# A change to a kernel

A Trainium2 kernel in raw Bass. Each change is traced through the code before it is run; then its result is given, and at the end why.

## The inputs

From the reference program:

~~~python
D_MODEL = 1024
BATCH = 1
SEQ = 512
DEPTH = 2
HEAD_DIM = 64
MIX_WIDTH = D_MODEL
A_HEADS = 4
DIFF_QK_DIM = HEAD_DIM // 2
DIFF_V_DIM = HEAD_DIM
B_HEADS = 6
C_HEADS = 6
DILATED_PATTERNS = ((128, 1), (512, 4), (2048, 16))
Q_BLOCK = 128
ROPE_THETA = 10000.0
D_FF = 2816
CONV_WIDTH = 3
NORM_EPS = 1e-6
SUBLN_EPS = 1e-5
FORGET_BIAS_INIT = 4.0
A_Q = A_HEADS * 2 * DIFF_QK_DIM
A_K = A_HEADS * 2 * DIFF_QK_DIM
A_V = A_HEADS * DIFF_V_DIM
B_W = B_HEADS * HEAD_DIM
C_W = C_HEADS * HEAD_DIM
IN_COLS = A_Q + A_K + A_V + 3 * B_W + 3 * C_W + C_HEADS
DEPTH_2 = 1
CHUNK = 64
N_MEM = 256
D_MIX = D_MODEL
D_RNN = D_MIX // 2
D_ATT = D_MIX - D_RNN
N_RNN_BLOCKS = 8
RNN_BLOCK = D_RNN // N_RNN_BLOCKS
CONV_WIDTH_2 = 4
RG_LRU_C = 8.0
N_ATT_HEADS = 8
ATT_HEAD_DIM = D_ATT // N_ATT_HEADS
LEFT_CHUNKS = 8
BAND = (LEFT_CHUNKS + 1) * CHUNK
REL_CLIP = 128
N_XHEADS = 4
XHEAD_DIM = D_MODEL // N_XHEADS
N_GROUPS = 4
EXPERTS_PER_GROUP = 8
N_EXPERTS = N_GROUPS * EXPERTS_PER_GROUP
def setup_inputs(seed=0):
    out = dict(first_inputs(seed))
    for name, value in second_inputs(seed + 1).items():
        if name != "x":
            out[name + "_2"] = value
    return out
def setup_inputs(seed=0):
    import zlib
    import numpy as np
    out = dict(_drawn_inputs(seed))
    spreads = {}
    factors = {'g_attn': 3.802,
     'subln_g': 3.404,
     'g_mlp': 3.593,
     'conv_b': 3.867,
     'rnn_ba_2': 8.0,
     'rnn_bx_2': 4.858,
     'gn_att_w_2': 3.18,
     'ln2_w_2': 8.0,
     'mem_norm_w_2': 8.0,
     'router_group_b_2': 64.0,
     'router_expert_b_2': 38.352,
     'final_norm_w_2': 7.772,
     'ln3_w_2': 8.0}
    for name, (base, spread) in spreads.items():
        noise = np.random.default_rng([zlib.crc32(name.encode()), seed]).standard_normal(out[name].shape)
        drawn = base * np.exp(spread * noise) if base else spread * noise
        out[name] = jnp.asarray(drawn.astype(out[name].dtype))
    for name, factor in factors.items():
        out[name] = (out[name] * factor).astype(out[name].dtype)
    return out
~~~

## The kernel

This version passes the check below. Parts that the changes do not touch are left out, as marked.

~~~python
import math
from contextlib import ExitStack
import numpy as np
import concourse.bass as bass
from concourse import mybir
P = 128
T = 512
NT = T // P
D = 1024
KD = D // P
DEPTH = 2
HD = 64
A_HEADS, B_HEADS, C_HEADS = 4, 6, 6
HEADS = A_HEADS + B_HEADS + C_HEADS
PAIRS = HEADS // 2
# ... lines 16 to 19 left out
QUARTER = 256
RING = 5
NEG = -1.0e30
NORM_EPS, SUBLN_EPS, EPS2 = 1e-6, 1e-5, 1e-6
D_RNN = 512
CT = D_RNN // P
W_CONV2 = 4
HEADS2 = 8
XHEADS, XDIM = 4, 256
NMEM = 256
# ... lines 30 to 34 left out
SUB = 64
# ... lines 36 to 40 left out
SPARE = {q: n for n, q in enumerate(q for q in range(TURNS) if TURN[q] is None)}
COLUMN = [EXPERTS + len(SPARE) * (b // TURNS) + SPARE[b % TURNS] if TURN[b % TURNS] is None else 8 * (b // TURNS) + TURN[b % TURNS] for b in range(BLOCKS)]
IN_SLOTS, OUT_SLOTS, UP_SLOTS, DOWN_SLOTS = 12, 4, FH, (FH + 1) // 2
SLOTS = IN_SLOTS + OUT_SLOTS + 2 * (UP_SLOTS + DOWN_SLOTS)
assert SLOTS == 50 and SLOTS % RING == 0
HALVES = [2] * (IN_SLOTS + OUT_SLOTS) + ([2] * (UP_SLOTS + DOWN_SLOTS - 1) + [0]) * 2
CUM = [sum(HALVES[:i]) for i in range(SLOTS + 1)]
# ... lines 48 to 53 stand in the diff
MOD_BLOCKS = 6 * D // MOD_COLS
MOD_CHUNKS = MOD_BLOCKS * KD
# ... lines 56 to 76 left out
E_LN1, E_CW, E_CB, E_BA, E_BX, E_LAM, E_GR, E_GA, E_LN2, E_MEM, E_LN3, E_FIN = 0, 8, 24, 28, 32, 36, 40, 44, 48, 56, 64, 72
# ... lines 78 to 80 left out
K_ID, K_ON, K_OD, K_OR, K_BO, K_RA, K_RB, K_TRI = (6 * T + P * i for i in range(8))
K_SEL = K_TRI + P
# ... lines 83 to 102 left out
def tiles_before(jobs):
    return [sum(1 if job[0] == "A" else 2 for job in jobs[:i]) for i in range(len(jobs) + 1)]
JOBS = jobs_of_layer()
# ... lines 106 to 108 left out
UNITS = 2 * len(JOBS)
PTILES = tiles_before(JOBS)[-1]
JOBS2 = [("D", pair, 2 * pair, qb) for pair in range(HEADS2 // 2) for qb in range(NT)]
# ... lines 112 to 119 left out
PIECE = KD * QUARTER // 2
CH_ATT = sum(3 if job[0] == "A" else 1 for job in JOBS)
CH_LAYER = 4 + CH_NORM + CH_ROPE * len(ROPE) + N_LOGSIG + CH_ATT + CH_MLP * FT
def build(nc, a):
    with ExitStack() as ctx:
        def sb(name, shape, dt=F32):
            return ctx.enter_context(nc.sbuf_tensor(name, shape, dt))
        def sem(name):
            return ctx.enter_context(nc.semaphore(name))
        shared = {"hT": [P, KD, T], "arena": [P, 26624], "S": [P, NS, T], "tmp": [P, 6 * T], "kc": [P, NK]}
        with ExitStack() as twins:
            hT_r, arena_r, S_r, tmp_r, kc_r = [twins.enter_context(nc.sbuf_tensor(n + "_r", shape, F32R)) for n, shape in shared.items()]
        hT, arena, S, tmp, kc = [sb(n, shape) for n, shape in shared.items()]
# ... lines 133 to 141 left out
        h_lo = arena_r[:, 22528:26624].rearrange("p (k t) -> p k t", k=KD)
# ... lines 143 to 148 left out
        onesR, blk64 = kc[:, K_OR:K_OR + P], kc[:, K_BO:K_BO + P]
        toep = sb("toep", [P, 2, T])
        sq = tmp[:, 0:2 * T].rearrange("p (b t) -> p b t", b=2)
        hn = tmp[:, 2 * T:4 * T].rearrange("p (b t) -> p b t", b=2)
        raw, t1 = sq, hn
        rot = tmp[:, 4 * T:6 * T].rearrange("p (b t) -> p b t", b=2)
# ... lines 155 to 159 left out
        std = sb("std", [P, T])
        rs = sb("rs", [P, T])
        pcall = sb("pcall", [P, DEPTH, NCOL])
        pc = sb("pc", [P, NCOL])
        pc2 = sb("pc2", [P, NPRM2 + 16])
# ... lines 165 to 174 left out
        epsc = sb("epsc", [P, 3])
# ... lines 176 to 194 left out
        blkM = sb("blkM", [P, EXPERTS], I32)
        psum = ctx.enter_context(nc.psum_tensor("bank", [P, 8, 512], F32))
# ... lines 197 to 203 stand in the diff
        xr = S
        xc = qk[:, 0:CT, :]
        r_gate = [hn[:, 0, :], hn[:, 1, :], rot[:, 0, :], rot[:, 1, :]]
        i_gate = [S[:, c, :] for c in range(CT)]
        h_rec = [gpad[:, 0, 0:T], gpad[:, 1, 0:T]]
        xq = qk[:, 0:8, :]
        xk = big[:, 8 * T:12 * T].rearrange("p (k m) -> p k m", k=KD)
# ... lines 211 to 216 stand in the diff
        row_ids, block_ids = kc[:, K_RA:K_RA + P], kc[:, K_RB:K_RB + BLOCKS]
        ering = arena[:, 0:24576].rearrange("p (r c) -> p r c", r=6)
# ... lines 219 to 223 left out
        xtok = [S[:, 2 * t:2 * t + 2, :].rearrange("p a t -> p (a t)") if t < 2 else tmp[:, 2 * T + (t - 2) * D:2 * T + (t - 1) * D] for t in range(NT)]
# ... lines 225 to 281 left out
                eng.wait_ge(s["tiles_done"], tiles(l, CUM[i + 1]))
            else:
                eng.wait_ge(s["down_done"], l * 2 * KD + (2 * KD + (KD if i < SLOTS - 1 else 2 * KD)))
        def w_slot(memory, i, piece):
            at = (i % RING) * 2 * PIECE + piece * PIECE
            return memory[:, at:at + PIECE]
        def proj_lo(memory, i, piece):
            at = (i % PROJ_RING) * 2 * PIECE + piece * PIECE
            return memory[:, at:at + PIECE]
        def proj_hi(i, piece):
            at = (PROJ_RING + i % 2) * 2 * PIECE + piece * PIECE
# ... lines 293 to 297 left out
        def pieces2(i):
            return pieces(DEPTH, 0) + 2 * i
        def next_layer(l):
            return nc.s_assert_within(l + 1, 1, DEPTH - 1, skip_runtime_bounds_check_because="the branch is taken for l < DEPTH - 1 only")
        def tiles(l, n):
            return l * TILES + TILES + n
        block = ctx.enter_context(nc.Block())
        @block.sync
        def _(sp):
# ... lines 307 to 335 left out
                    sp.wait_ge(s["tiles_done"], base(TILES, CUM[j + 1]))
                else:
                    sp.wait_ge(s["down_done"], base(2 * KD, KD if j < SLOTS - 1 else 2 * KD))
            def load(p, dst, src):
                n, w = dst.shape[1:]
                for h in range(2):
                    at = (slice(0, P), slice(h * n // 2, (h + 1) * n // 2)) if n > 1 else (slice(0, P), slice(0, 1), slice(h * w // 2, (h + 1) * w // 2))
# ... lines 343 to 386 left out
                        sp.wait_ge(s["tiles_done"], tiles(l, 2))
# ... lines 388 to 411 left out
            for m, w in enumerate(("rnn_wa_2", "rnn_wx_2")):
# ... lines 413 to 416 left out
            sp.dma_start(gcol[:, :], a["ln3_cols"]).then_inc(s["router_in"], 16)
            sp.dma_start(rb[:, :], bass.AP(a["router_b"].tensor, 0, [[0, P], [1, NR]])).then_inc(s["router_in"], 16)
# ... lines 419 to 425 stand in the diff
                        slot_free(DEPTH, i)
                    else:
                        sp.wait_ge(s["tiles_done"], tiles(DEPTH, 2 * (i - PROJ_RING) + 2))
                    load(i % PROJ_RING, wring[:, i % PROJ_RING, :, :], w[:, :, c * QUARTER:(c + 1) * QUARTER])
# ... lines 430 to 460 left out
            sp.wait_ge(s["tiles_done"], tiles(DEPTH, 2 * SLOTS2))
# ... lines 462 to 483 left out
        def _(pe):
            mm = nc.tensor.matmul
            pe.sem_inc(s["tiles_done"], TILES)
# ... lines 487 to 500 left out
            def keep_busy(b, n, width=T):
                for _ in range(n):
                    mm(b[:, 0:width], onesD, one6[:, 0:width], start=True, stop=True)
# ... lines 504 to 535 left out
            def proj_mm(b, i, k, j, lo, start, stop):
                at = (k % 4) * QUARTER + j * P
# ... lines 538 to 553 left out
                            ins.then_inc(s["tiles_done"], 1)
            def proj_token(b, i, j, lo, between=None):
                for t in range(2):
# ... lines 557 to 559 left out
                    for k in range(KD):
                        at = (k % 4) * QUARTER
# ... lines 562 to 569 left out
            def mem_feature(b, i, j):
                for k in range(KD):
                    at = (k % 4) * QUARTER + j * P
                    w_h, w_l = proj_hi(i, k // 4)[:, at:at + P], proj_lo(arena_r, i, k // 4)[:, at:at + P]
                    mm(b[:, 0:NMEM], w_h, mem_part(mem_hi, k), start=k == 0, stop=False)
                    mm(b[:, 0:NMEM], w_h, mem_part(mem_lo, k), start=False, stop=False)
                    ins = mm(b[:, 0:NMEM], w_l, mem_part(mem_hi, k), start=False, stop=k == KD - 1)
                return ins
            def mem_token(b, i, t):
                for k in range(KD):
                    at = (k % 4) * QUARTER
                    w_h, w_l = proj_hi(i, k // 4)[:, at:at + QUARTER], proj_lo(arena_r, i, k // 4)[:, at:at + QUARTER]
                    x_h, x_l = mem_part(mem_hi, k, t * P, t * P + P), mem_part(mem_lo, k, t * P, t * P + P)
                    mm(b[:, 0:QUARTER], x_h, w_h, start=k == 0, stop=False)
                    mm(b[:, 0:QUARTER], x_l, w_h, start=False, stop=False)
                    ins = mm(b[:, 0:QUARTER], x_h, w_l, start=False, stop=k == KD - 1)
                return ins
            def normed_lo(k):
# ... lines 588 to 599 left out
            def attention(jobs, U, N, J, Q, scores, lows=None, copied=None, beside=None):
                n = len(jobs)
                tile0 = tiles_before(jobs)
                for j in range(n + LAG + 1):
                    if j < n:
                        if j >= 2:
                            pe.wait_ge(s["max_ready"], U + 2 * (j - 1))
                        scores(jobs[j], [bank[(2 * j + m) % NS] for m in range(2)])
                    if beside is not None:
                        beside(j)
                    if LAG <= j < n + LAG:
                        jj = j - LAG
                        if jj == 0 and copied is not None:
                            pe.wait_ge(s["o_copied"], copied)
                        for tile in range(tile0[jj], tile0[jj + 1]):
                            u = 2 * jj + tile - tile0[jj]
                            pe.wait_ge(s["p_ready"], N + (tile + 1))
                            if tile >= 2:
                                pe.wait_ge(s["pt_ready"], N + (tile - 1))
                            for kb in range(jobs[jj][3] + 1):
                                ins = nc.tensor.transpose(bank[4 + tile % 2][:, kb * P:(kb + 1) * P], probs(u)[:, kb * P:(kb + 1) * P], ident)
                            ins.then_inc(s["t_done"], 1)
                    if j >= LAG + 1:
                        jj = j - LAG - 1
                        _, _, g, qb = jobs[jj]
                        pe.wait_ge(s["pt_ready"], N + tile0[jj + 1])
                        if qb == 0 and g >= 4:
                            pe.wait_ge(s["o_copied"], Q + (g // 2 - 1))
                            if lows is not None and g >= 8:
                                pe.wait_ge(s["o_low"], lows + (g // 2 - 3))
                        for kb in range(qb + 1):
                            for tile in range(tile0[jj + 1] - 2, tile0[jj + 1]):
                                head = g + tile - (tile0[jj + 1] - 2)
                                ins = mm(bank[6 + g // 2 % 2][HD * (head % 2):HD * (head % 2) + HD, qb * P:(qb + 1) * P], v[:, kb, head * HD:(head + 1) * HD],
                                         turned(tile)[:, kb * P:(kb + 1) * P], start=kb == 0, stop=kb == qb)
                        ins.then_inc(s["pv_done"], 1)
            def layer_scores(job, banks):
# ... lines 637 to 644 left out
                if kind == "C":
                    for m in range(2):
                        at = K_SEL + (2 * h + m) * P
# ... lines 648 to 681 left out
            with pe.Fori(0, DEPTH) as l:
# ... lines 683 to 685 left out
                for h in range(2 * IN_SLOTS + 1):
                    if h < 2 * IN_SLOTS:
# ... lines 688 to 692 left out
                        if h == 0:
                            def arrived(k):
# ... lines 695 to 699 left out
                            half(bank[h % 2], i, j, normed_lo, lambda: [early(l, n) for n in early_slots(h, 0)]).then_inc(s["tiles_done"], 1)
# ... lines 701 to 744 left out
                    ins.then_inc(s["tiles_done"], 1)
# ... lines 746 to 750 left out
                    proj_half(bank[d % 2], i, j, normed_lo).then_inc(s["tiles_done"], 1)
# ... lines 752 to 763 left out
                for hh in range(2):
# ... lines 765 to 777 left out
                                ins.then_inc(s["tiles_done"], 1)
                        i += 1
                    for c in range(DOWN_SLOTS):
                        pe.wait_ge(s["lo_ready"], pieces(l, i + 1))
                        both = range(min(2, FH - 2 * c))
                        parts = [(j, d0, d0 + 4) for d0 in (0, 4) for j in both] if c == 0 else [(j, 0, KD) for j in both]
                        for j, d0, d1 in parts:
# ... lines 785 to 793 left out
                            if f < FH - 1 and d1 == KD:
                                ins.then_inc(s["tiles_done"], 1)
                        i += 1
            L = DEPTH
            pe.wait_ge(s["mem_scaled"], 2)
            pe.wait_ge(s["x_updated"], 54)
            for k in range(KD):
# ... lines 801 to 806 stand in the diff
                    pe.wait_ge(s["lo_ready"], pieces2(i + 1))
                if h >= 2:
                    pe.wait_ge(s["acc_copied"], L * 24 + h - 1)
                if h == 0:
                    def arrived(k):
# ... lines 812 to 819 left out
                elif h >= 2:
                    half = proj_half if h < 16 else proj_token
                    half(bank[h % 2], i, j, normed_lo).then_inc(s["tiles_done"], 1)
                if h == 2:
                    pe.wait_ge(s["rs_ready"], DEPTH + 1)
                    for t in range(NT):
                        ins = nc.tensor.transpose(bank[6][:, t * P:(t + 1) * P], late_scale[:, t * P:(t + 1) * P], ident)
# ... lines 827 to 832 stand in the diff
                    if c >= 2:
                        pe.wait_ge(s["gates_ready"], 2 * (c - 1))
                    for m in range(2):
                        mm(bank[2 + 2 * (c % 2) + m][:, :], wgate[:, m, c, :], xc[:, c, :], start=True, stop=True).then_inc(s["gate_done"], 1)
            acc2 = L * 24 + 2 * IN2
            pe.wait_ge(s["acc_copied"], acc2)
            pe.wait_ge(s["gates_ready"], 2 * CT)
            def scores2(job, banks):
                _, pair, _, qb = job
                w = (qb + 1) * P
                for m in range(2):
                    p0 = HD * m
# ... lines 845 to 857 stand in the diff
                    pe.wait_ge(s["fin_gain"], 2)
                mm(bank[7][0:SUB, :], wrt_pad[:, k * NR:k * NR + SUB], xT[:, k, :], start=k == 0, stop=k == KD - 1)
                ins = mm(bank[7][SUB:P, :], onesD[:, 0:SUB], sq[:, k % 2, :], start=k == 0, stop=k == KD - 1)
                ins.then_inc(s["sq_used" if k < KD - 1 else "logits_done"], 1)
# ... lines 862 to 866 left out
            def to_x(i0, first, lo, arrived, chunk=None):
                for d in range(KD):
                    i, j = i0 + d // 2, d % 2
                    if j == 0:
                        pe.wait_ge(s["lo_ready"], pieces2(i + 1))
                    if d >= 2:
                        pe.wait_ge(s["x_updated"], first + d - 1)
                        proj_half(bank[d % 2], i, j, lo).then_inc(s["tiles_done"], 1)
                        if chunk is not None:
                            if d == 2:
                                chunk(0)
                            chunk(d - 1)
                    elif d == 0:
                        proj_pair(i, lo, arrived)
# ... lines 881 to 904 stand in the diff
                pe.wait_ge(s["acc_copied"], acc2 + 16 + (h - 1 if h else 0))
                if h == 0:
                    def arrived(k):
                        pe.wait_ge(s["h_ready"], 6 * KD + (k + 1))
                        pe.wait_ge(s["h_lo_ready"], 6 * KD + (k + 1))
                    proj_pair(i, normed_lo, arrived)
                elif h >= 2:
                    proj_half(bank[h % 2], i + h // 2, h % 2, normed_lo).then_inc(s["tiles_done"], 1)
            i += 4
            pe.wait_ge(s["acc_copied"], acc2 + 24)
            U, J, G = L * UNITS + UNITS2, L * PTILES + PTILES2, L * len(JOBS) + len(JOBS2)
# ... lines 916 to 942 left out
            def arrived(k):
# ... lines 944 to 1094 left out
                mm(bank[last_bank[c][t]][:, :], last_of[:, t * P:(t + 1) * P], ysb[:, 1, c * T:(c + 1) * T], start=t >= 2, stop=True).then_inc(s["tiles_done"], 1)
# ... lines 1096 to 1105 left out
        def _(act):
# ... lines 1107 to 1111 left out
            def norm_sum(n, before, b=7, also=None):
                for k in range(KD):
# ... lines 1114 to 1116 left out
                    if k >= 2:
                        act.wait_ge(s["sq_used"], n * KD + (k - 1))
                    af(sq[:, k % 2, :], xT[:, k, :], ACT.Square).then_inc(s["sq_ready"], 1)
                act.wait_ge(s["sq_used"], n * KD + KD)
                af(std[:, :], bank[b][:, :], ACT.Sqrt, bias=epsc[:, 0:1]).then_inc(s["std_ready"], 1)
            def norm_shift(n, shift):
                for k in range(KD):
                    act.wait_ge(s["hn_ready"], n * KD + (k + 1))
                    af(hT_r[:, k, :], hn[:, k % 2, :], ACT.Identity, bias=pc[:, shift + k:shift + k + 1]).then_inc(s["h_ready"], 1)
# ... lines 1126 to 1132 stand in the diff
                for j in range(n + LAG + 1):
                    if j < n:
                        w = (jobs[j][3] + 1) * P
                        for u in (2 * j, 2 * j + 1):
                            act.wait_ge(s["max_ready"], U + (u + 1))
                            af(probs(u)[:, 0:w], probs(u)[:, 0:w], ACT.Exp, scale=-1.0, bias=mx[:, 1, u % 8:u % 8 + 1],
                               accum_out=mx[:, 2, u % 8:u % 8 + 1]).then_inc(s["exp_done"], 1)
                        if after is not None:
                            after(jobs[j])
                    if LAG <= j < n + LAG:
                        jj = j - LAG
                        w = (jobs[jj][3] + 1) * P
                        for tile in range(tile0[jj], tile0[jj + 1]):
                            act.wait_ge(s["t_done"], N + (tile + 1))
                            if tile >= 4:
                                act.wait_ge(s["pv_done"], J + (job_of[tile - 4] + 1))
                            af(turned(tile)[:, 0:w], bank[4 + tile % 2][:, 0:w], ACT.Copy).then_inc(s["pt_ready"], 1)
                    if j >= LAG + 2 and last_of_pair(jobs[j - LAG - 2]):
# ... lines 1151 to 1156 stand in the diff
            def early(l, n):
                if 2 <= n < EARLY + 2:
                    job = n - 2
                    w = (JOBS[job][3] + 1) * P
                    act.wait_ge(s["t_done"], l * PTILES + (job + 1))
                    if job >= 2:
                        act.wait_ge(s["pv_done"], l * len(JOBS) + (job - job % 2))
                    af(turned(job % 2)[:, 0:w], bank[4][:, 0:w], ACT.Copy).then_inc(s["pt_ready"], 1)
# ... lines 1165 to 1181 left out
                    act.wait_ge(s["tiles_done"], tiles(l, CUM[j + 1]))
                elif HALVES[j]:
                    act.wait_ge(s["tiles_done"], l * TILES + CUM[j + 1])
# ... lines 1185 to 1188 left out
            def proj_split2(i):
                w_wait2(act, i)
                if i >= 2:
                    act.wait_ge(s["tiles_done"], tiles(DEPTH, 2 * (i - 1)))
                elif HALVES[SLOTS - 2 + i]:
                    act.wait_ge(s["tiles_done"], DEPTH * TILES + CUM[SLOTS - 1 + i])
                else:
                    act.wait_ge(s["down_done"], DEPTH * 2 * KD + 2 * KD)
                for piece in range(2):
                    af(proj_hi(i, piece), proj_lo(arena, i, piece), ACT.Copy).then_inc(s["hi_ready"], 1)
# ... lines 1199 to 1228 left out
                    act.wait_ge(s["tiles_done"], tiles(l, h + 1))
# ... lines 1230 to 1281 left out
                    act.wait_ge(s["tiles_done"], l * TILES + (TILES + CUM[IN_SLOTS + OUT_SLOTS + n] + 2))
# ... lines 1283 to 1291 left out
            L = DEPTH
# ... lines 1293 to 1320 left out
            for h in range(2 * IN2):
                if h >= 16:
                    act.wait_ge(s["tiles_done"], tiles(L, h + 1))
                    if h == 16:
                        act.wait_ge(s["acc_copied"], L * 24 + 16)
                        act.wait_ge(s["rs_ready"], DEPTH + 2)
                    c, t0 = (h - h % 2 - 16) * P, 2 * (h % 2)
                    for t in range(2):
                        ins = af(v[:, t0 + t, c:c + 2 * P], bank[h % 2][:, t * 2 * P:(t + 1) * 2 * P], ACT.Copy, scale=token_rs[:, t0 + t:t0 + t + 1])
# ... lines 1330 to 1335 stand in the diff
                    af(sq[:, h % 2, :], xT[:, h - 2, :], ACT.Square).then_inc(s["sq_ready"], 1)
                if h == FIN_AT:
                    act.wait_ge(s["sq_used"], (2 * L + 2) * KD)
                    af(std[:, :], bank[7][:, :], ACT.Sqrt, bias=epsc[:, 0:1]).then_inc(s["std_ready"], 1)
                if 4 <= h < 8:
                    c = h - 4
                    for m, g in enumerate((r_gate[c], i_gate[c])):
                        act.wait_ge(s["gate_done"], 2 * c + m + 1)
                        at = (E_BA, E_BX)[m] + c
# ... lines 1345 to 1351 left out
                if h == 10:
                    act.wait_ge(s["acc_copied"], L * 24 + 8)
                for c in {10: (0, 1), 11: (2, 3)}.get(h, ()):
                    af(g_rec[:, c, :], g_rec[:, c, :], ACT.Gelu_apprx_tanh).then_inc(s["rec_g"], 1)
                for c in {13: (0, 1), 14: (2, 3)}.get(h, ()):
                    act.wait_ge(s["rec_u"], c + 1)
                    af(r_gate[c], r_gate[c], ACT.Sqrt).then_inc(s["rec_s"], 1)
            def next_bias(job):
# ... lines 1360 to 1411 stand in the diff
                if j < n:
                    act.wait_ge(s["max_ready"], U + j + 1)
                    if j >= NS:
                        act.wait_ge(s["t_done"], J + j - NS + 1)
                    af(S[:, j % NS, 0:NMEM], bank[j % NS][:, 0:NMEM], ACT.Exp, scale=XDIM ** -0.5, bias=mx[:, 1, j % 8:j % 8 + 1],
# ... lines 1417 to 1504 left out
                    act.wait_ge(s["tiles_done"], tiles(DEPTH, 2 * SLOTS2) + 2 * t + 2)
# ... lines 1506 to 1511 left out
        def _(dve):
            vec = nc.vector
            base = [0, 0]
            def link(ins):
                base[1] += 1
                ins.then_inc(s["chain"], 1)
                dve.wait_ge(s["chain"], base[0] + base[1])
            def stt(out, in0, sc, in1, op0, op1):
                return vec.scalar_tensor_tensor(out=out, in0=in0, scalar=sc, in1=in1, op0=op0, op1=op1)
# ... lines 1521 to 1585 left out
                    vec.tensor_tensor(rs[:, :], sq[:, 0, :], sq[:, 1, :], ALU.add).then_inc(s["sq_used"], 2)
                elif k > 1:
                    dve.wait_ge(s["sq_used"], n * KD + k)
                    vec.tensor_tensor(rs[:, :], rs[:, :], sq[:, k % 2, :], ALU.add).then_inc(s["sq_used"], 1)
# ... lines 1590 to 1621 left out
            def norm_rest(done, k, at=0):
                dve.wait_ge(s["h_ready"], done + (k + 1))
                vec.tensor_tensor(h_lo[:, at + k, :], hn[:, k % 2, :], hT_r[:, at + k, :], ALU.subtract).then_inc(s["h_lo_ready"], 1)
# ... lines 1625 to 1627 left out
                    vec.tensor_tensor(proj_lo(arena_r, i, piece), proj_lo(arena, i, piece), proj_hi(i, piece), ALU.subtract).then_inc(s["lo_ready"], 1)
            def proj_rest2(i):
                for piece in range(2):
                    dve.wait_ge(s["hi_ready"], pieces2(i) + (piece + 1))
                    vec.tensor_tensor(proj_lo(arena_r, i, piece), proj_lo(arena, i, piece), proj_hi(i, piece), ALU.subtract).then_inc(s["lo_ready"], 1)
# ... lines 1633 to 1636 left out
                    vec.tensor_tensor(w_slot(arena_r, i, piece), w_slot(arena, i, piece), w_hi[i % 2][piece], ALU.subtract).then_inc(s["lo_ready"], 1)
# ... lines 1638 to 1646 left out
            def attention(jobs, U, N, mask_of, before=None, after=None):
                n = len(jobs)
                tile0 = tiles_before(jobs)
                for j in range(n + 1):
                    if j < n:
                        w = (jobs[j][3] + 1) * P
                        if before is not None:
                            before(jobs[j])
                        for m in range(2):
                            u = 2 * j + m
                            dve.wait_ge(s["s_done"], U + (u + 1))
                            if j >= NS:
                                dve.wait_ge(s["t_done"], N + tile0[j - NS + 1])
                            c = u % 8
                            vec.memset(small[:, 54 + u % 4:55 + u % 4], 0.0)
                            vec.tensor_tensor_reduce(probs(u)[:, 0:w], bank[u % NS][:, 0:w], mask_of(jobs[j], m)[:, T - w:T], 1.0, 3.0e38,
                                                     ALU.add, ALU.min, mx[:, 1, c:c + 1]).then_inc(s["max_ready"], 1)
                    if j >= 1:
                        jj = j - 1
                        w = (jobs[jj][3] + 1) * P
                        u0, u1, c = 2 * jj, 2 * jj + 1, 2 * jj % 8
                        dve.wait_ge(s["exp_done"], U + (u1 + 1))
                        link(vec.reciprocal(mx[:, 0, c:c + 2], mx[:, 2, c:c + 2]))
                        r0, r1 = mx[:, 0, c:c + 1], mx[:, 0, c + 1:c + 2]
                        for u, r in ((u0, r0), (u1, r1)):
                            vec.tensor_scalar(probs(u)[:, 0:w], probs(u)[:, 0:w], r, None, ALU.mult).then_inc(s["p_ready"], 1)
                    if after is not None:
                        after(j)
# ... lines 1675 to 1733 left out
            with dve.Fori(0, DEPTH) as l:
# ... lines 1735 to 1778 left out
                attention(LATER, l * UNITS + 2 * EARLY, l * PTILES + EARLY, lambda job, m: kc[:, K_MB:K_MB + T] if job[0] == "B" else kc[:, K_MA:K_MA + T],
                          after=lambda j: (first_squares(l, j), out_rest(l, j)))
# ... lines 1781 to 1788 left out
                    dve.wait_ge(s["tiles_done"], tiles(l, CUM[IN_SLOTS] + d + 1))
# ... lines 1790 to 1825 left out
                                    vec.tensor_scalar(mem_tok[:, m, :], mem_tok[:, m, :], small[:, 26 + m:27 + m], None, ALU.mult).then_inc(s["mem_scaled"], 1)
# ... lines 1827 to 1831 left out
            L = DEPTH
# ... lines 1833 to 1846 left out
                dve.wait_ge(s["tiles_done"], tiles(L, h + 1))
# ... lines 1848 to 1865 left out
            def rec_root(c):
                dve.wait_ge(s["rec_t"], c + 1)
                link(vec.tensor_scalar(h_rec[c % 2], r_gate[c], 1.0, None, ALU.add))
                link(vec.reciprocal(h_rec[c % 2], h_rec[c % 2]))
                stt(r_gate[c], h_rec[c % 2], 2.0, r_gate[c], ALU.mult, ALU.mult).then_inc(s["rec_u"], 1)
            def rec_scan(c):
                dve.wait_ge(s["rec_s"], c + 1)
                dve.wait_ge(s["rec_in"], c + 1)
                link(vec.tensor_tensor(xc[:, c, :], xc[:, c, :], r_gate[c], ALU.mult))
                dve.wait_ge(s["rec_a"], c + 1)
# ... lines 1876 to 1881 stand in the diff
            proj_rest2(2)
            conv2(1)
# ... lines 1884 to 1918 left out
            proj_rest2(8)
            for c in range(CT):
                rec_scan(c)
                if c == 1:
# ... lines 1923 to 1932 stand in the diff
                        dve.wait_ge(s[f"toep_in{h % 4}"], 16 * (h // 4 + 1))
                        bias = bias_of(h)
# ... lines 1935 to 1954 stand in the diff
                    add_to_x(d, bank[d % 2], None)
                    if d in (1, 3):
                        proj_rest2(i + 2 + d // 2)
                    if beside is not None:
                        beside(d)
# ... lines 1960 to 1980 stand in the diff
                    out_low(2 * g + dt, L * PAIRS + HEADS2 // 2 + 2 * g + dt + 1, o_lo[2 * g + dt], bank[6 + dt][:, :])
            U = L * UNITS + UNITS2
            n = XHEADS * NT
            for j in range(n + 1):
                if j < n:
                    c = j % 8
                    dve.wait_ge(s["s_done"], U + j + 1)
                    link(vec.tensor_reduce(mx[:, 0, c:c + 1], bank[j % NS][:, 0:NMEM], AX.X, ALU.max))
                    vec.tensor_scalar(mx[:, 1, c:c + 1], mx[:, 0, c:c + 1], -XDIM ** -0.5, None, ALU.mult).then_inc(s["max_ready"], 1)
                if j >= 1:
# ... lines 1991 to 1993 left out
                    buf = S[:, (j - 1) % NS, 0:NMEM]
# ... lines 1995 to 1998 left out
            dve.wait_ge(s["router_in"], 48)
            vec.memset(wrt_pad[:, KD * NR:(KD - 1) * NR + SUB], 0.0)
# ... lines 2001 to 2007 stand in the diff
            vec.reciprocal(token_scale, token_std).then_inc(s["rs_ready"], 1)
            dve.wait_ge(s["rs_ready"], DEPTH + 3)
            tt = vec.tensor_tensor
            for t in range(NT):
                ins = stt(rlog[:, t, :], bank[6][:, t * P:t * P + NR], token_scale[:, t:t + 1], rb[:, :], ALU.mult, ALU.add)
# ... lines 2013 to 2095 left out
            def expert_act(b, first=False):
                if not first:
                    dve.wait_ge(s["actT_turned"], b)
                for half in range(2):
                    at = slice(half * SUB, (half + 1) * SUB)
# ... lines 2101 to 2149 left out
                    dve.wait_ge(s["tiles_done"], tiles(DEPTH, 2 * SLOTS2) + 2 * t + c + 1)
# ... lines 2151 to 2250 left out
~~~

## The check

Each version is built for the chip and then run in the instruction-level simulator with its race detector on. The run must end, and the outputs must be finite and agree with the reference within bounds. A version can fail by a data race, a semaphore race, a deadlock, NaN or inf, wrong values, a read of memory that it has not written, or a refusal by the build. The simulator fills memory that was never written with NaN and refuses most reads of bytes that still belong to an earlier tile.

## Change 1, to the kernel above

~~~diff
--- before.py
+++ after.py
@@ -48,6 +48,11 @@
 TILES = CUM[SLOTS]
 IN2, OUT2 = 10, 4
 SLOTS2 = IN2 + OUT2 + 16
+XK_AT = IN2
+OUT_AT = XK_AT + 4
+XV_AT = OUT_AT + OUT2
+XQ_AT = XV_AT + 4
+XO_AT = XQ_AT + 4
 PROJ = IN_SLOTS + OUT_SLOTS
 PROJ_RING = 3
 MOD_COLS = 2 * D
@@ -197,7 +202,7 @@
         bank = [psum[:, i, :] for i in range(8)]
         mem_tok = arena[:, 24576:26624].rearrange("p (m c) -> p m c", m=2)
         memT = kc[:, 0:KD * NMEM].rearrange("p (k m) -> p k m", k=KD)
-        mem_hi = arena_r[:, 10240 + 16 * T:10240 + 24 * T].rearrange("p (t c) -> p t c", t=NT)[:, :, 0:T]
+        mem_hi = arena_r[:, 10240 + 4 * T:10240 + 8 * T].rearrange("p (t c) -> p t c", t=NT)
         mem_full = kc[:, 0:KD * NMEM].rearrange("p (t c) -> p t c", t=NT)
         mem_lo = kc_r[:, 0:KD * NMEM].rearrange("p (t c) -> p t c", t=NT)
         late_scale, token_rs = kc[:, K_SEL:K_SEL + T], small[:, 0:NT]
@@ -211,6 +216,7 @@
         xv = big[:, 12 * T:16 * T].rearrange("p (m c) -> p m c", m=2)
         o2 = v[:, :, T:2 * T]
         a_rec, g_rec = o2, qk[:, 4:8, :]
+        squares = [sq[:, 0, :], sq[:, 1, :], rot[:, 0, :], rot[:, 1, :]]
         o_lo = [kc_r[:, d * T:(d + 1) * T] if d < 6 else arena_r[:, 22528 + d * T:22528 + (d + 1) * T] for d in range(KD)]
         row_is = wgate[:, :, :, :]
         block_is = toep[:, 1, 0:2 * NT * BLOCKS].rearrange("p (j t b) -> p j t b", j=2, t=NT)
@@ -419,7 +425,7 @@
             sp.wait_ge(s["tiles_done"], tiles(DEPTH - 1, CUM[SLOTS - DOWN_SLOTS]))
             sp.dma_start(mem_tok, a["mem_2"].rearrange("b (m p) d -> p (b m) d", p=P)).then_inc(s["mem_in"], 16)
             i = 0
-            for name, n in (("w_in_2", IN2), ("w_out_2", OUT2), ("xk_w_2", 4), ("xv_w_2", 4), ("xq_w_2", 4), ("xo_w_2", 4)):
+            for name, n in (("w_in_2", IN2), ("xk_w_2", 4), ("w_out_2", OUT2), ("xv_w_2", 4), ("xq_w_2", 4), ("xo_w_2", 4)):
                 w = a[name][0].rearrange("(k p) n -> p k n", p=P)
                 for c in range(n):
                     if i < PROJ_RING:
@@ -801,6 +807,9 @@
                 for m in range(2):
                     ins = nc.tensor.transpose(bank[2 + k // 2][:, (k % 2 * 2 + m) * P:(k % 2 * 2 + m + 1) * P], mem_tok[:, m, k * P:(k + 1) * P], ident)
                 ins.then_inc(s["mem_turned"], 1)
+            def group_sum(grp, total):
+                pe.wait_ge(s["sq_used"], 6 * KD + CT * grp + CT - 1)
+                mm(bank[7][:, :], onesR, total, start=True, stop=True).then_inc(s["sq_used"], 1)
             for h in range(2 * IN2):
                 i, j = divmod(h, 2)
                 if j == 0:
@@ -827,6 +836,9 @@
                     ins.then_inc(s["mem_turned"], 1)
                 if h == KD + 3:
                     norm_summed(2 * L + 1)
+                if h == 2 * IN2 - 3:
+                    pe.wait_ge(s["std_ready"], 2 * L + 2)
+                    group_sum(0, late_scale)
                 if 4 <= h < 8:
                     c = h - 4
                     pe.wait_ge(s["conv2_ready"], c + 1)
@@ -845,13 +857,15 @@
                     mm(banks[m][:, 0:w], qk[p0:p0 + HD, 8 + pair, qb * P:(qb + 1) * P], qk[p0:p0 + HD, 12 + pair, 0:w],
                        start=True, stop=True).then_inc(s["s_done"], 1)
             attention(JOBS2, L * UNITS, L * PTILES, L * len(JOBS), L * PAIRS, scores2)
-            pe.wait_ge(s["o_copied"], L * PAIRS + HEADS2 // 2)
-            for grp in range(2):
-                if grp:
-                    pe.wait_ge(s["std_ready"], 7)
-                for k in range(CT):
-                    pe.wait_ge(s["sq_ready"], 6 * KD + CT * grp + k + 1)
-                    mm(bank[7][:, :], onesR, sq[:, k % 2, :], start=k == 0, stop=k == CT - 1).then_inc(s["sq_used"], 1)
+            pe.wait_ge(s["mem_scaled"], 4)
+            for h in range(8):
+                if h % 2 == 0:
+                    pe.wait_ge(s["lo_ready"], pieces2(XK_AT + h // 2 + 1))
+                if h >= 2:
+                    pe.wait_ge(s["acc_copied"], acc2 + h - 1)
+                if h == 3:
+                    group_sum(1, std[:, :])
+                mem_feature(bank[h % 2], XK_AT + h // 2, h % 2).then_inc(s["tiles_done"], 1)
             def route_chunk(k):
                 pe.wait_ge(s["sq_ready"], 8 * KD + k + 1)
                 if k == 0:
@@ -881,24 +895,19 @@
                 if chunk is not None:
                     chunk(KD - 1)
             def arrived(k):
-                if k == CT:
-                    keep_busy(bank[5], 3)
                 pe.wait_ge(s["h_ready"], 5 * KD + (k + 1))
                 pe.wait_ge(s["h_lo_ready"], 5 * KD + (k + 1))
-            to_x(IN2, 64, normed_lo, arrived)
+            pe.wait_ge(s["acc_copied"], acc2 + 8)
+            to_x(OUT_AT, 64, normed_lo, arrived)
             norm_summed(7)
-            i = IN2 + OUT2
             pe.wait_ge(s["x_updated"], 72)
-            for h in range(16):
+            for h in range(8):
                 if h % 2 == 0:
-                    pe.wait_ge(s["lo_ready"], pieces2(i + h // 2 + 1))
-                if h == 0:
-                    pe.wait_ge(s["mem_scaled"], 4)
+                    pe.wait_ge(s["lo_ready"], pieces2(XV_AT + h // 2 + 1))
                 if h >= 2:
-                    pe.wait_ge(s["acc_copied"], acc2 + h - 1)
-                half = mem_feature if h < 8 else mem_token
-                half(bank[h % 2], i + h // 2, h % 2).then_inc(s["tiles_done"], 1)
-            i += 8
+                    pe.wait_ge(s["acc_copied"], acc2 + 8 + h - 1)
+                mem_token(bank[h % 2], XV_AT + h // 2, h % 2).then_inc(s["tiles_done"], 1)
+            i = XQ_AT
             for h in range(8):
                 if h % 2 == 0:
                     pe.wait_ge(s["lo_ready"], pieces2(i + h // 2 + 1))
@@ -1126,7 +1135,7 @@
             def norm_hi(k, hn0):
                 act.wait_ge(s["hn_ready"], hn0 + (k + 1))
                 af(hT_r[:, k, :], hn[:, k % 2, :], ACT.Copy).then_inc(s["h_ready"], 1)
-            def attention(jobs, U, N, J, out, after=None):
+            def attention(jobs, U, N, J, out, after=None, tail=None):
                 n = len(jobs)
                 tile0 = tiles_before(jobs)
                 job_of = [i for i in range(n) for _ in range(tile0[i + 1] - tile0[i])]
@@ -1151,6 +1160,8 @@
                         pair = jobs[j - LAG - 2][2] // 2
                         act.wait_ge(s["pv_done"], J + (j - LAG - 1))
                         af(out(pair), bank[6 + pair % 2][:, :], ACT.Copy).then_inc(s["o_copied"], 1)
+                if tail is not None:
+                    tail()
                 pair = jobs[n - 1][2] // 2
                 act.wait_ge(s["pv_done"], J + n)
                 af(out(pair), bank[6 + pair % 2][:, :], ACT.Copy).then_inc(s["o_copied"], 1)
@@ -1330,6 +1341,15 @@
                     ins.then_inc(s["acc_copied"], 1)
                 if h % 2 and h < 2 * IN2 - 1:
                     proj_split2((h + 1) // 2 + 1)
+                if h == 2 * IN2 - 5:
+                    for k in range(CT):
+                        act.wait_ge(s["rec_ready"], k + 1)
+                        af(S[:, k, :], xc[:, k, :], ACT.Square).then_inc(s["sq_ready"], 1)
+                if h == 2 * IN2 - 3:
+                    for k in range(2):
+                        af(mem_hi[:, 2 * k:2 * k + 2, :], mem_full[:, 2 * k:2 * k + 2, :], ACT.Copy).then_inc(s["mem_ready"], 1)
+                    act.wait_ge(s["sq_used"], 6 * KD + CT)
+                    af(late_scale, bank[7][:, :], ACT.Sqrt, bias=epsc[:, 0:1]).then_inc(s["std_ready"], 1)
                 if 2 <= h < KD + 2:
                     if h >= 4:
                         act.wait_ge(s["sq_used"], (2 * L + 1) * KD + (h - 3))
@@ -1360,52 +1380,51 @@
                 if job[3] == NT - 1 and job[2] + 4 < HEADS2:
                     for m in range(2):
                         load_bias(job[2] + 4 + m)
-            attention(JOBS2, L * UNITS, L * PTILES, L * len(JOBS), lambda p: o2[:, p, :], next_bias)
-            for grp in range(2):
-                q0 = 6 * KD + CT * grp
+            attention(JOBS2, L * UNITS, L * PTILES, L * len(JOBS), lambda p: o2[:, p, :], next_bias, lambda: proj_split2(XK_AT + 1))
+            def take_key(h):
+                act.wait_ge(s["tiles_done"], tiles(L, 2 * XK_AT + h + 1))
+                af(xk[:, h, :], bank[h % 2][:, 0:NMEM], ACT.Copy).then_inc(s["acc_copied"], 1)
+            def group_hi(grp):
                 for k in range(CT):
-                    act.wait_ge(s["sq_used"], q0 + k - 1)
-                    if grp:
-                        act.wait_ge(s["o_copied"], L * PAIRS + k + 1)
-                        src = o2[:, k, :]
-                    else:
-                        act.wait_ge(s["rec_ready"], k + 1)
-                        src = xc[:, k, :]
-                    af(sq[:, k % 2, :], src, ACT.Square).then_inc(s["sq_ready"], 1)
-                if grp:
-                    for k in range(CT):
-                        act.wait_ge(s["g_ready"], k + 1)
-                        af(hT_r[:, k, :], hn[:, k % 2, :], ACT.Copy).then_inc(s["h_ready"], 1)
-                act.wait_ge(s["sq_used"], q0 + CT)
-                af(std[:, :], bank[7][:, :], ACT.Sqrt, bias=epsc[:, 0:1]).then_inc(s["std_ready"], 1)
+                    act.wait_ge(s["g_ready"], CT * grp + k + 1)
+                    af(hT_r[:, CT * grp + k, :], S[:, k, :], ACT.Copy).then_inc(s["h_ready"], 1)
             for k in range(CT):
-                act.wait_ge(s["g_ready"], CT + k + 1)
-                af(hT_r[:, CT + k, :], hn[:, k % 2, :], ACT.Copy).then_inc(s["h_ready"], 1)
-            proj_split2(IN2 + 1)
+                act.wait_ge(s["o_copied"], L * PAIRS + k + 1)
+                af(squares[k], o2[:, k, :], ACT.Square).then_inc(s["sq_ready"], 1)
+            take_key(0)
+            proj_split2(XK_AT + 2)
+            take_key(1)
+            group_hi(0)
+            act.wait_ge(s["sq_used"], 7 * KD)
+            af(std[:, :], bank[7][:, :], ACT.Sqrt, bias=epsc[:, 0:1]).then_inc(s["std_ready"], 1)
+            take_key(2)
+            take_key(3)
+            proj_split2(XK_AT + 3)
+            take_key(4)
+            take_key(5)
+            proj_split2(OUT_AT)
+            group_hi(1)
+            take_key(6)
+            take_key(7)
+            proj_split2(OUT_AT + 1)
             def beside_out2(k):
                 if k in (0, 3, 6):
-                    proj_split2(IN2 + 2 + k // 3)
-                if k in (1, 2):
-                    af(mem_hi[:, 2 * k - 2:2 * k, :], mem_full[:, 2 * k - 2:2 * k, :], ACT.Copy).then_inc(s["mem_ready"], 1)
+                    proj_split2(OUT_AT + 2 + k // 3)
             norm_sum(7, 64, also=beside_out2)
-            proj_split2(IN2 + OUT2 + 1)
-            for h in range(16):
-                act.wait_ge(s["tiles_done"], tiles(L, 2 * (IN2 + OUT2) + h + 1))
-                if h < 8:
-                    af(xk[:, h, :], bank[h % 2][:, 0:NMEM], ACT.Copy).then_inc(s["acc_copied"], 1)
-                else:
-                    c = (h - 8) // 2 * QUARTER
-                    af(xv[:, h % 2, c:c + QUARTER], bank[h % 2][:, 0:QUARTER], ACT.Copy).then_inc(s["acc_copied"], 1)
+            proj_split2(XV_AT + 1)
+            for h in range(8):
+                act.wait_ge(s["tiles_done"], tiles(L, 2 * XV_AT + h + 1))
+                c = h // 2 * QUARTER
+                af(xv[:, h % 2, c:c + QUARTER], bank[h % 2][:, 0:QUARTER], ACT.Copy).then_inc(s["acc_copied"], 1)
                 if h % 2:
-                    if h < KD:
-                        norm_hi(h - 1, 4 * KD)
-                        norm_hi(h, 4 * KD)
-                    proj_split2(IN2 + OUT2 + (h + 1) // 2 + 1)
+                    norm_hi(h - 1, 4 * KD)
+                    norm_hi(h, 4 * KD)
+                    proj_split2(XV_AT + (h + 1) // 2 + 1)
             for h in range(8):
-                act.wait_ge(s["tiles_done"], tiles(L, 2 * (IN2 + OUT2 + 8) + h + 1))
+                act.wait_ge(s["tiles_done"], tiles(L, 2 * XQ_AT + h + 1))
                 af(xq[:, h, :], bank[h % 2][:, :], ACT.Copy).then_inc(s["acc_copied"], 1)
                 if h % 2:
-                    proj_split2(IN2 + OUT2 + 8 + (h + 1) // 2 + 1)
+                    proj_split2(XQ_AT + (h + 1) // 2 + 1)
             U, J, G = L * UNITS + UNITS2, L * PTILES + PTILES2, L * len(JOBS) + len(JOBS2)
             n = XHEADS * NT
             for j in range(n + 4):
@@ -1876,6 +1895,12 @@
                 link(vec.tensor_tensor_scan(h_rec[c % 2], a_rec[:, c, :], xc[:, c, :], 0.0, ALU.mult, ALU.add))
                 dve.wait_ge(s["rec_g"], c + 1)
                 vec.tensor_tensor(xc[:, c, :], h_rec[c % 2], g_rec[:, c, :], ALU.mult).then_inc(s["rec_ready"], 1)
+            def group_total(grp, total, parts):
+                for k in range(1, CT):
+                    dve.wait_ge(s["sq_ready"], 6 * KD + CT * grp + k + 1)
+                    if k > 1:
+                        dve.wait_ge(s["sq_used"], 6 * KD + CT * grp + k - 1)
+                    vec.tensor_tensor(total, parts[0] if k == 1 else total, parts[k], ALU.add).then_inc(s["sq_used"], 1)
             take(0)
             take(1)
             conv2(0)
@@ -1923,10 +1948,15 @@
                     take(14)
             take(15)
             proj_rest2(9)
+            dve.wait_ge(s["acc_copied"], L * 24 + 16)
+            group_total(0, late_scale, [S[:, k, :] for k in range(CT)])
             norm_recip(2 * L + 1)
             for k in range(KD):
                 stt(xT[:, k, :], xT[:, k, :], pc2[:, E_FIN + k:E_FIN + k + 1], rs[:, :], ALU.mult, ALU.mult).then_inc(s["x_updated"], 1)
             proj_rest2(10)
+            for k in range(2):
+                dve.wait_ge(s["mem_ready"], KD + k + 1)
+                vec.tensor_tensor(mem_lo[:, 2 * k:2 * k + 2, :], mem_full[:, 2 * k:2 * k + 2, :], mem_hi[:, 2 * k:2 * k + 2, :], ALU.subtract).then_inc(s["mem_scaled"], 1)
             def ready_bias(job):
                 if job[3] == 0:
                     for h in (job[2], job[2] + 1):
@@ -1935,20 +1965,31 @@
                         link(vec.tensor_scalar(bias, bias, -1.0, None, ALU.mult))
                         link(vec.memset(bias[0:HD, T - HD:T], -NEG))
             attention(JOBS2, L * UNITS, L * PTILES, lambda job, m: bias_of(job[2] + m), ready_bias)
-            for grp, g in enumerate((E_GR, E_GA)):
-                dve.wait_ge(s["std_ready"], 7 + grp)
-                link(vec.reciprocal(rs[:, :], std[:, :]))
-                src = (xc, o2)[grp]
+            def group_scaled(grp):
+                src, g = ((xc, E_GR), (o2, E_GA))[grp]
+                for k in range(CT):
+                    stt(S[:, k, :], src[:, k, :], pc2[:, g + k:g + k + 1], rs[:, :], ALU.mult, ALU.mult).then_inc(s["g_ready"], 1)
+            def group_rest(grp):
                 for k in range(CT):
                     at = CT * grp + k
-                    if at >= 2:
-                        dve.wait_ge(s["h_ready"], 5 * KD + (at - 1))
-                        dve.wait_ge(s["h_lo_ready"], 5 * KD + (at - 1))
-                    stt(hn[:, k % 2, :], src[:, k, :], pc2[:, g + k:g + k + 1], rs[:, :], ALU.mult, ALU.mult).then_inc(s["g_ready"], 1)
-                    if k >= 1:
-                        norm_rest(5 * KD + CT * grp, k - 1, CT * grp)
-                norm_rest(5 * KD + CT * grp, CT - 1, CT * grp)
-            proj_rest2(IN2 + 1)
+                    dve.wait_ge(s["h_ready"], 5 * KD + (at + 1))
+                    vec.tensor_tensor(h_lo[:, at, :], S[:, k, :], hT_r[:, at, :], ALU.subtract).then_inc(s["h_lo_ready"], 1)
+            dve.wait_ge(s["std_ready"], 7)
+            link(vec.reciprocal(rs[:, :], late_scale))
+            dve.wait_ge(s["t_done"], L * PTILES + tiles_before(JOBS2)[len(JOBS2) - 2])
+            group_scaled(0)
+            proj_rest2(XK_AT + 1)
+            group_total(1, std[:, :], squares)
+            proj_rest2(XK_AT + 2)
+            group_rest(0)
+            dve.wait_ge(s["std_ready"], 8)
+            link(vec.reciprocal(rs[:, :], std[:, :]))
+            proj_rest2(XK_AT + 3)
+            dve.wait_ge(s["h_lo_ready"], 5 * KD + CT)
+            group_scaled(1)
+            proj_rest2(OUT_AT)
+            group_rest(1)
+            proj_rest2(OUT_AT + 1)
             def to_x(i, beside=None):
                 for d in range(KD):
                     dve.wait_ge(s["tiles_done"], tiles(L, 2 * i + d + 1))
@@ -1960,21 +2001,17 @@
             def beside_out2(d):
                 if 1 <= d <= SUMMED:
                     sum_square(7, d - 1)
-                if d in (4, 5):
-                    t = 2 * (d - 4)
-                    dve.wait_ge(s["mem_ready"], KD + d - 3)
-                    vec.tensor_tensor(mem_lo[:, t:t + 2, :], mem_full[:, t:t + 2, :], mem_hi[:, t:t + 2, :], ALU.subtract).then_inc(s["mem_scaled"], 1)
                 if d == KD - 1:
-                    proj_rest2(IN2 + OUT2)
+                    proj_rest2(XV_AT)
             def beside_query(k):
                 if k % 2:
-                    proj_rest2(IN2 + OUT2 + 2 + k // 2)
+                    proj_rest2(XV_AT + 2 + k // 2)
             dve.wait_ge(s["x_updated"], 64)
-            to_x(IN2, beside_out2)
-            proj_rest2(IN2 + OUT2 + 1)
+            to_x(OUT_AT, beside_out2)
+            proj_rest2(XV_AT + 1)
             norm_recip(8)
             norm_split(6 * KD, E_LN2, beside_query)
-            for i in range(IN2 + OUT2 + 6, IN2 + OUT2 + 14):
+            for i in range(XV_AT + 6, XO_AT + 2):
                 proj_rest2(i)
             def cross_rest(g):
                 for dt in range(2):
@@ -2001,7 +2038,7 @@
             for k in range(KD):
                 ins = vec.tensor_scalar(wrt[:, k, :], wrt[:, k, :], pc2[:, E_LN3 + k:E_LN3 + k + 1], None, ALU.mult)
             ins.then_inc(s["fin_gain"], 1)
-            to_x(IN2 + OUT2 + 12)
+            to_x(XO_AT)
             dve.wait_ge(s["logits_done"], 1)
             vec.tensor_copy(rs[0:NR, :], bank[7][0:NR, :]).then_inc(s["logits_out"], 1)
             dve.wait_ge(s["std_ready"], 10)
~~~

### Trace

1. The hunks, in order.
 - Constants XK_AT=10, OUT_AT=14, XV_AT=18, XQ_AT=22, XO_AT=26.
 - `mem_hi` moves from arena columns 18432:22528 (first half of each row) to 12288:14336.
 - `squares` names sq0, sq1, rot0, rot1.
 - SP loads `xk_w_2` before `w_out_2`.
 - PE gains `group_sum` on bank 7, called at h=17 and inside a new XK loop. The old ones-matmuls and the XK half of the 16-trip loop go.
 - ACT `attention` gains `tail`. ACT squares `xc` into S at h=15, and at h=17 writes `mem_hi` and a square root into `late_scale`.
 - The ACT tail is rewritten with `take_key` and `group_hi`.
 - DVE gains `group_total`, an early `mem_lo`, `group_scaled` and `group_rest`, with shifted `proj_rest2` indices.

2. Weight order. SP counts w_in 0..9, xk 10..13, w_out 14..17, xv 18..21, xq 22..25, xo 26..29, which sums to SLOTS2=30. PE, ACT and DVE use the same bases. The tile totals are 2·10, then 28, 36, 44 and 52 at the starts of OUT, XV, XQ and XO. They match.

3. Does the new `mem_hi` hit live data? 12288 is 10240+4·512. The ring takes 5·2048=10240 columns, so this region is consistent with qk[:,4:8], which is `g_rec`; the declaration of `qk` is left out. The last read of `g_rec` is `vec.tensor_tensor(xc..., g_rec...).then_inc(s["rec_ready"], 1)`. ACT waits for rec_ready 1..4 at h=15 and writes `mem_hi` at h=17. The later overwrite, `xq[:, h, :]`, waits for XQ tiles, which PE issues after all `mem_token` calls. Shape [P,4,512] equals that of `mem_full`, so `mem_part` indexes both alike. Values now sit untouched in v's first half during attention.

4. Is `mem_full` complete at h=17? The first KD increments of `mem_ready` are in lines left out. PE's last memory transposes precede `if h == KD + 3`, and ACT at h=17 has waited for tile 18. The printed lines show no conflict.

5. Squares in S at h=15. `i_gate` is S. `rec_scan` waits for `rec_in` before raising rec_ready, so consumption precedes the overwrite. sq_ready stands at 48 after the norm's eight squares, then reaches 49..52. `group_total(0)` waits for 50, 51, 52 and raises sq_used to 49, 50, 51. For k=2 it waits for 49 and for k=3 for 50, which closes the in-place read-after-write. PE waits for 6·8+3=51 and raises 52. ACT waits for 52.

6. Is there a cycle around h=15..17? ACT at h=15 needs rec_ready 4. `rec_scan(3)` needs roots from ACT h=14, the Gelu results, and take(14), for which PE needs pieces of slot 7. DVE then does take(15) and proj_rest2(9), fed by ACT's split 9, which precedes the square block. PE h=17 raises tile 18 before `group_sum`, so ACT can reach its h=17 block. `group_sum` also needs std_ready 6, given at FIN_AT. That constant is left out. ACT's h=17 block waits for PE, so FIN_AT must be below 17. The squares end at h=9 and PE sums at h=11, so a smaller value is possible; nothing printed contradicts it.

7. Bank 7. The h=17 matmul follows std_ready 6, so the previous root has been read. Attention pair 1 writes bank 7 only after pt_ready, issued by ACT after its root into `late_scale`. For group 1, PE waits for sq_used 6·8+4+3=55. DVE reaches it after all four squares of o2, which ACT issues after the last o_copied. Bank 7 is then read out. The root waits for 56.

8. `late_scale` lifetime. Its old PE read is the h=2 transpose, long before acc_copied 16. DVE writes the sum, PE reads it, ACT overwrites it after sq_used 52, and DVE takes the reciprocal after std_ready 7. It now lives across attention. The addresses behind `bias_of` are left out, so an overlap there cannot be formed.

9. `group_scaled(0)` writes all of S after `t_done` reaches tiles_before[14]=28. Are u=28..31 still in S? The DVE reuse wait is `tile0[j - NS + 1]`, meaning job j-NS has been turned before job j writes. Two units per job gives eight buffers if NS is 4. Units 28..31 are then 4..7 modulo 8, outside the four S rows, while 24..27 belong to jobs 12 and 13 and are covered by count 28. The definition of `probs` is left out, but this arithmetic supports the wait. If the other four share tmp, ACT's `squares` come after pv_done of all jobs.

10. XK loop. h=0 needs slot 10, which DVE completes before attention. Banks 0 and 1 last held scores 28 and 29; DVE read them before their p_ready, which PE awaited. h=2 needs slot 11: ACT splits it in `tail` (tile 20), and DVE finishes it before `group_total(1)`. h=3 needs acc2+2 from `take_key(1)`, issued before `group_hi(0)` and before the wait for 56, so no circle forms. h=4 needs slot 12, split after tile 22 and finished before `group_rest(0)`. h=6 needs slot 13, split after tile 24 and finished after std_ready 8. Slot 14 is split after tile 26, slot 15 after tile 28. Each wait is met by earlier work. `take_key` writes xk at big[8T:12T], the old query rows if `big` is that region, after pv_done of all jobs.

11. Group handoff. g_ready 1..4 and then 5..8 guard ACT's reads of S. h_ready 41..44 guards `group_rest(0)`. DVE waits for h_lo_ready 44 before `group_scaled(1)` overwrites S, and the ACT readers are covered by h_ready 44. hT_r writes follow tile 20, the last reader of the old contents. `std` as total is read by PE before sq_used 56, then rewritten by ACT.

12. Group 1 counting: DVE's first increment comes after std_ready 7, itself after sq_used 52, so the order between PE and DVE increments holds.

13. OUT, XV and XQ. PE waits for acc2+8 before `to_x` and x_updated 72 before XV. ACT's splits 16, 17, 18 wait for tiles 30, 32, 34, then 19 for 36. DVE finishes 16, 17, 18, 19, then 20..23 beside the norm, then 24..27. acc_copied climbs by 8, 16, 24, as PE expects. The last wait on mem_scaled is 4, reached at the early `mem_lo`.

14. Legality: all PSUM operands are on PE, ACT or DVE. The Trainium skill (PSUM page) requires engines to be kept apart per bank and quadrant, and steps 7 and 10 show waits doing that. Each `group_sum` matmul is a single start/stop group over bank 7.

15. No fault follows from the printed lines. The riskiest new access is `group_scaled(0)` overwriting S before attention's last transposes, closed by the t_done wait for 28. Remaining doubt lies in FIN_AT and the bias buffers. The forecast is a pass.

Verdict before the run: it passes the check (chance of passing: 76 in 100).

### Result

The version passed the check. It also gave the right result on a Trainium2 chip.

## Why change 1 passed

A near version failed with a data race:

~~~text
RaceCondition: Single-core race (core 0)
READ(arena) without proper synchronization with prior op WRITE(arena) which is Activation instruction #950, but this READ is only synchronized with Activation instructions through #947.
Prior Instruction I-14322 : ACT Activation wait:S[pv_done]>=96 out=[dt.float32@arena_set+22016:[[26624, 128], [1, 512]]] in=[dt.float32@bank_set+3584:[[4096, 128], [1, 512]], 0, 1, 0] func=ActivationFunctionType.Copy  update:S[o_copied]++1
Current Instruction I-14326 : ACT Activation out=[dt.float32@tmp_set+2560:[[3072, 128], [1, 512]]] in=[dt.float32@arena_set+22016:[[26624, 128], [1, 512]], 0, 1, 0] func=ActivationFunctionType.Square  update:S[sq_ready]++1
~~~

From that version to this one:

~~~diff
--- before.py
+++ after.py
@@ -1390,4 +1390,5 @@
                     af(hT_r[:, CT * grp + k, :], S[:, k, :], ACT.Copy).then_inc(s["h_ready"], 1)
             for k in range(CT):
+                act.wait_ge(s["o_copied"], L * PAIRS + k + 1)
                 af(squares[k], o2[:, k, :], ACT.Square).then_inc(s["sq_ready"], 1)
             take_key(0)
~~~

The place most exposed is ACT reading its own last attention output. `attention` ends with `af(out(pair), bank[6 + pair % 2][:, :], ACT.Copy).then_inc(s["o_copied"], 1)`, and the rewritten ACT code that follows the call next runs `af(squares[k], o2[:, k, :], ACT.Square)`. Both are on ACT, but issue order does not show that the copy has landed. The line that keeps it right is `act.wait_ge(s["o_copied"], L * PAIRS + k + 1)`. With L=2 and PAIRS=8 it asks for 17, 18, 19 and 20, one finished copy per square.

The near version lacks only that wait. Its message names the pair: the copy from bank 7 (`bank_set+3584`, 7·512) to `arena_set+22016`, and a `Square` reading the same columns into `tmp_set+2560`, which is `rot[:, 1, :]`, so k=3. The read was synchronized through Activation #947, while the write is #950.

The rule comes from the message: a read needs proper synchronization with the completion of the write, even on one engine. The Trainium skill's Vector page agrees in kind, having measured a stale ScalarE accumulator output used as the next `scale`. For a full-tile copy followed by `Square` it gives no measurement, and the near version on a chip is not run. The kernel before the change held the same wait in its `if grp:` branch.

The trace in hindsight. No step decided this pair. Step 7 comes nearest, with squares "which ACT issues after the last o_copied", but that is issue order only; the wait for 17 to 20 is never quoted, and step 15 ranks another access as riskiest. The S reuse it names does hold: 14 jobs of two tiles give 28. 

Steps 3, 4, 6, 8, 9 and 10 lean on left-out lines: the declaration of `qk`, the first KD increments of `mem_ready`, FIN_AT, `bias_of`, `probs` and `big`. The pass shows no race or deadlock from any of these in the simulator; the chip gave the right result in its own run.

To carry over. When a change moves or rewrites ScalarE work that reads an SBUF tile written by an earlier ScalarE instruction, check that a wait from which that write's completion follows, with the right count per tile, or an explicit drain still stands before each read.
